# A change to a kernel

A Trainium2 kernel in Tile. Each change is traced through the code before it is run; then its result is given, and at the end why.

## The inputs

From the reference program:

~~~python
D_MODEL = 1024
BATCH = 1
SEQ = 512
DEPTH = 2
MEM_TOKENS = 256
GRID_W = 64
A_HEADS = 4
A_HEAD_DIM = D_MODEL // 8
A_WIDTH = A_HEADS * A_HEAD_DIM
A_CONV = 5
A_CHUNK = 128
B_HEADS = 8
B_HEAD_DIM = D_MODEL // 16
B_WIDTH = B_HEADS * B_HEAD_DIM
NA_ROWS = 8
NA_COLS = 16
C_HEADS = 8
C_HEAD_DIM = D_MODEL // 16
C_WIDTH = C_HEADS * 2 * C_HEAD_DIM
Q_BLOCK = 128
X_HEADS = 4
X_HEAD_DIM = D_MODEL // X_HEADS
FFN_HIDDEN = -(-8 * D_MODEL // (3 * 256)) * 256
ROPE_THETA = 10000.0
LN_EPS = 1e-5
DEEPNORM_ALPHA = (2 * DEPTH) ** 0.25
DEEPNORM_BETA = (8 * DEPTH) ** -0.25
N_EVEN = (DEPTH + 1) // 2
N_ODD = DEPTH // 2
EVEN_IN = 4 * A_WIDTH + 4 * A_HEADS + 3 * B_WIDTH
STATE_NEG = -1e30
HALF = D_MODEL // 2
HGRN_HEADS = 4
HGRN_DIM = HALF // HGRN_HEADS
HGRN_CHUNK = 64
FOX_HEADS = 8
FOX_DIM = HALF // FOX_HEADS
LRU_WIDTH = HALF
LRU_BLOCKS = 8
LRU_BLOCK_DIM = LRU_WIDTH // LRU_BLOCKS
LRU_C = 8.0
CONV_WIDTH = 4
SB_HEADS = 8
SB_DIM = HALF // SB_HEADS
EPS = 1e-5
def setup_inputs(seed=0):
    out = dict(first_inputs(seed))
    for name, value in second_inputs(seed + 1).items():
        if name != "x":
            out[name + "_2"] = value
    return out
def setup_inputs(seed=0):
    import zlib
    import numpy as np
    out = dict(_drawn_inputs(seed))
    spreads = {}
    factors = {'even_rpb': 25.489,
     'odd_lambda': 8.0,
     'odd_subln_g': 8.0,
     'ev_fox_bf_2': 64.0,
     'hgrn_lb_2': 5.585,
     'ev_hgrn_norm_g_2': 33.103,
     'od_conv_b_2': 3.782,
     'od_gate_a_b_2': 63.76,
     'od_gate_x_b_2': 22.004}
    for name, (base, spread) in spreads.items():
        noise = np.random.default_rng([zlib.crc32(name.encode()), seed]).standard_normal(out[name].shape)
        drawn = base * np.exp(spread * noise) if base else spread * noise
        out[name] = __import__('jax').numpy.asarray(drawn.astype(out[name].dtype))
    for name, factor in factors.items():
        out[name] = (out[name] * factor).astype(out[name].dtype)
    return out
~~~

## The kernel

This version passes the check below. Parts that the changes do not touch are left out, as marked.

~~~python
import math
from contextlib import ExitStack
import numpy as np
import concourse.bass as bass
from concourse import mybir
F32 = mybir.dt.float32
F32R = mybir.dt.float32r
U8 = mybir.dt.uint8
AF = mybir.ActivationFunctionType
ALU = mybir.AluOpType
AX = mybir.AxisListType
PSUM = bass.MemoryType.PSUM
P = 128
S = 512
D = 1024
KT = 8
MEM = 256
FF = 2816
FT = FF // P
DN_ALPHA = (2 * 2) ** 0.25
LN_EPS = 1e-5
LAM_INIT = 0.8 - 0.6 * math.exp(-0.3 * 1)
FPARTS = (8, 7, 7)
NEG = -1e30
LEVELS = (64, 32, 16, 8, 4, 2, 1)
def _blocks_a(w):
    k, n = w.shape
    return np.ascontiguousarray(
        w.reshape(k // P, P, n // P, P).transpose(2, 1, 0, 3)
    ).reshape(n // P, P, k)
def _blocks_b(w):
    k, n = w.shape
    nb = n // 512
    return np.ascontiguousarray(
        w.reshape(k // 256, 2, P, nb, 512).transpose(3, 0, 2, 1, 4)
    ).reshape(nb * (k // 256), P, 1024)
def _cols(v):
    return np.ascontiguousarray(v.reshape(-1, P).T)
# ... lines 39 to 67 left out
    nb = np.zeros((8, P, 3, 256), np.float32)
    for kind, (qc0, kcol) in enumerate(NA_KINDS()):
# ... lines 70 to 82 left out
        kv = f["mem_wkv"][l]
# ... lines 84 to 86 left out
    def ffn(pre, gu, dn):
        a = _blocks_a(gu)
        o[pre + "_gu"] = a
        off = 0
        for n, t in enumerate(FPARTS):
            o[f"{pre}_d{n}"] = _blocks_a(dn[off * P : (off + t) * P])
            off += t
# ... lines 94 to 96 left out
    lnp = [(f["ln_g"][l, j], f["ln_b"][l, j]) for l in range(2) for j in range(3)]
# ... lines 98 to 121 left out
    def diag_pairs(g):
        r = np.zeros((4, P, P), np.float32)
        for n in range(8):
            s = 64 * (n % 2)
            r[n // 2, s : s + 64, s : s + 64] = g[n]
        return np.ascontiguousarray(r.transpose(1, 0, 2)).reshape(P, 512)
# ... lines 128 to 136 left out
def NA_KINDS():
    edge = np.concatenate([np.arange(8), np.arange(56, 64)])
    left = np.concatenate([edge, np.arange(8, 24)])
    mid = np.arange(8, 40)
    right = np.concatenate([np.arange(40, 56), edge])
    return ((0, left), (16, mid), (48, right))
# ... lines 143 to 156 left out
    for kind, (qc0, kcol) in enumerate(NA_KINDS()):
# ... lines 158 to 172 left out
        right = (t // h) % 2
# ... lines 174 to 179 left out
class Prog:
    def __init__(self, ctx, tc, a):
        self.tc, self.nc, self.a = tc, tc.nc, a
        nc = tc.nc
        self.cp = ctx.enter_context(tc.tile_pool(name="cst", bufs=1))
        self.st = ctx.enter_context(tc.tile_pool(name="state", bufs=1))
        self.wp = ctx.enter_context(tc.tile_pool(name="wts", bufs=4))
        self.ps = ctx.enter_context(tc.tile_pool(name="ps", bufs=4, space=PSUM))
        st = self.st
        self.XF = [st.tile([P, S], F32, name=f"xf{k}") for k in range(KT)]
        self.XH = [st.tile([P, S], F32R, name=f"xh{k}") for k in range(KT)]
        self.XL = [st.tile([P, S], F32R, name=f"xl{k}") for k in range(KT)]
        self.AO = [st.tile([P, S], F32, name=f"ao{k}") for k in range(KT)]
        cp = self.cp
        def load(name, shape, src):
            t = cp.tile(shape, F32, name="k_" + name)
            nc.gpsimd.dma_start(out=t, in_=src)
            return t
# ... lines 198 to 203 left out
        self.lnp = load("lnp", [P, 160], a["lnp"])
        rt = cp.tile([P, 4 * P], F32R, name="k_r")
# ... lines 206 to 210 left out
        ones = cp.tile([P, 3 * P], F32, name="k_ones")
        nc.vector.memset(ones[:, 0:P], 1.0 / D)
        nc.vector.memset(ones[:, P : 2 * P], 1.0 / P)
        nc.vector.memset(ones[:, 2 * P : 3 * P], -1.0)
        self.ones_d, self.ones_p = ones[:, 0:P], ones[:, P : 2 * P]
        nr = cp.tile([P, P], F32R, name="k_nr")
        nc.vector.tensor_copy(nr, ones[:, 2 * P : 3 * P])
        self.mones_r = nr
        cc = cp.tile([P, 4], F32, name="k_cc")
        nc.vector.memset(cc[:, 0:1], LN_EPS)
        nc.vector.memset(cc[:, 1:2], 1.0)
        self.eps, self.one = cc[:, 0:1], cc[:, 1:2]
        self.kv = {}
    def mm(self, tag="mm"):
        return self.ps.tile([P, S], F32, name="p_" + tag, tag=tag, bufs={"mm": 2, "sc": 4, "tp": 2}[tag])
    def four(self):
        return [self.mm("mm"), self.mm("mm"), self.mm("tp"), self.mm("tp")]
    def split(self, hi, lo, src, scale=1.0):
        nc = self.nc
        nc.scalar.activation(hi, src, AF.Copy, scale=scale)
        if scale == 1.0:
            nc.vector.tensor_tensor(lo, src, hi.bitcast(F32), ALU.subtract)
        else:
            nc.vector.scalar_tensor_tensor(lo, src, scale, hi.bitcast(F32), ALU.mult, ALU.subtract)
    def mm3(self, out, w, x, start, stop):
        nc = self.nc
        (wh, wl), (xh, xl) = w, x
        nc.tensor.matmul(out, wh, xh, start=start, stop=False)
        nc.tensor.matmul(out, wh, xl, start=False, stop=False)
        nc.tensor.matmul(out, wl, xh, start=False, stop=stop)
    def fetch(self, src, n=1024):
        nc = self.nc
        raw = self.wp.tile([P, 1024], F32, name="w_raw", tag="w_raw", bufs=3)
        hi = self.wp.tile([P, 1024], F32R, name="w_hi", tag="w_hi", bufs=4)
        lo = self.wp.tile([P, 1024], F32R, name="w_lo", tag="w_lo", bufs=4)
        nc.sync.dma_start(out=raw[:, :n], in_=src)
        self.split(hi[:, :n], lo[:, :n], raw[:, :n])
        return hi, lo
    def block_a(self, w, ps, xh, xl, c0=0, c1=S, kts=None):
        n = len(xh)
        for k in range(n):
            ws = slice(k * P, (k + 1) * P)
            self.mm3(ps[:, c0:c1], (w[0][:, ws], w[1][:, ws]), (xh[k][:, c0:c1], xl[k][:, c0:c1]), k == 0, k == n - 1)
    def proj_a(self, src, evac, halves=False, tags=("mm",)):
        nb = len(src)
        if not halves:
            for n, s in enumerate(src):
                w = self.fetch(s)
                ps = self.mm(tags[n % len(tags)])
                self.block_a(w, ps, self.XH, self.XL)
                evac(n, ps, 0, S)
            return
        ws = [self.fetch(s) for s in src]
        pss = self.four()[:nb]
        for c0 in (0, 256):
            for n in range(nb):
                self.block_a(ws[n], pss[n], self.XH, self.XL, c0, c0 + 256)
                evac(n, pss[n], c0, c0 + 256)
    def proj_b(self, src, lhs, ntile, evac):
        pss = self.four()[:ntile]
        for j in range(4):
            w = self.fetch(src[j])
            for t in range(ntile):
                for i in range(2):
                    k = 2 * j + i
                    ws = slice(i * 512, (i + 1) * 512)
                    self.mm3(pss[t], lhs(k, t), (w[0][:, ws], w[1][:, ws]), k == 0, k == 7)
        for t in range(ntile):
            evac(t, pss[t])
    def x_tile(self, k, t):
        c = slice(t * P, (t + 1) * P)
        return self.XH[k][:, c], self.XL[k][:, c]
    def add_partial(self, m, ps, first):
        nc = self.nc
        if first:
            nc.vector.scalar_tensor_tensor(self.XF[m], self.XF[m], DN_ALPHA, ps, ALU.mult, ALU.add)
        else:
            nc.vector.tensor_tensor(self.XF[m], self.XF[m], ps, ALU.add)
    def close_sublayer(self, src, hs, ls, first, ln, last=False):
        nc, tc = self.nc, self.tc
        n = len(hs)
        g0 = ln * 16
        with tc.tile_pool(name="ln", bufs=2, reuse_waits="tile") as lp:
            def statistics(c, sm, sq):
                st = self.mm("tp")
                nc.tensor.matmul(st[:, 0:256], self.ones_d, sm, start=True, stop=True)
                nc.tensor.matmul(st[:, 256:512], self.ones_d, sq, start=True, stop=True)
                r = lp.tile([P, 256], F32, name="ln_r", tag="ln_r")
                mu = lp.tile([P, 256], F32, name="ln_m", tag="ln_m")
                nc.scalar.activation(r, st[:, 0:256], AF.Square)
                nc.scalar.activation(mu, st[:, 0:256], AF.Copy)
                nc.vector.tensor_tensor(r, st[:, 256:512], r, ALU.subtract)
                nc.vector.tensor_scalar(r, r, 0.0, None, ALU.max)
                nc.scalar.activation(r, r, AF.Ln, bias=self.eps)
                nc.scalar.activation(r, r, AF.Exp, scale=-0.5)
                return mu, r
            def norm(m, c, mu, r, eng):
                g, b = self.lnp[:, g0 + m : g0 + m + 1], self.lnp[:, g0 + 8 + m : g0 + 9 + m]
                t = lp.tile([P, 256], F32, name="ln_t", tag="ln_t", bufs=8)
                eng.tensor_tensor(t, self.XF[m][:, c], mu, ALU.subtract)
                nc.vector.scalar_tensor_tensor(t, t, g, r, ALU.mult, ALU.mult)
                if not last:
                    nc.scalar.activation(self.XH[m][:, c], t, AF.Identity, bias=b)
                    nc.vector.scalar_tensor_tensor(
                        self.XL[m][:, c], t, b, self.XH[m][:, c].bitcast(F32), ALU.add, ALU.subtract
                    )
                return lambda: nc.scalar.activation(self.XF[m][:, c], t, AF.Identity, bias=b)
            held, stats = {}, None
            for half in range(2):
                c = slice(half * 256, half * 256 + 256)
                order = list(range(8)) if half == 0 else list(range(7, -1, -1))
                sm = lp.tile([P, 256], F32, name="ln_s", tag="ln_s")
                sq = lp.tile([P, 256], F32, name="ln_q", tag="ln_q")
                prev = None
                for at, m in enumerate(order):
                    w = held.get(m) if half == 1 and at < 4 else None
                    if w is None:
                        w = self.fetch(src[m], n * P)
                    held[m] = w
                    ps = self.mm(("mm", "sc")[at % 2])
                    self.block_a(w, ps, hs, ls, half * 256, half * 256 + 256)
                    if first:
                        nc.vector.scalar_tensor_tensor(
                            self.XF[m][:, c], self.XF[m][:, c], DN_ALPHA, ps[:, c], ALU.mult, ALU.add
                        )
                    else:
                        nc.vector.tensor_tensor(self.XF[m][:, c], self.XF[m][:, c], ps[:, c], ALU.add)
                    x2 = lp.tile([P, 256], F32, name="ln_x2", tag="ln_x2", bufs=3)
                    nc.scalar.activation(x2, self.XF[m][:, c], AF.Square)
                    eng = nc.vector if at == 7 else nc.gpsimd
                    if at == 1:
                        eng.tensor_tensor(sm, self.XF[order[0]][:, c], self.XF[m][:, c], ALU.add)
                        eng.tensor_tensor(sq, prev, x2, ALU.add)
                    elif at > 1:
                        eng.tensor_tensor(sm, sm, self.XF[m][:, c], ALU.add)
                        eng.tensor_tensor(sq, sq, x2, ALU.add)
                    prev = x2
                    if half == 1:
                        norm(at, slice(0, 256), *stats, nc.vector)()
                stats = statistics(c, sm, sq)
            rest = [norm(m, c, *stats, nc.gpsimd if m in (2, 5) else nc.vector) for m in range(8)]
            for f in rest:
                f()
    def close_mixer(self, src, ln):
        for k in range(KT):
            self.split(self.XH[k], self.XL[k], self.AO[k])
        self.close_sublayer(src, self.XH, self.XL, True, ln)
    def ffn(self, pre, ln, last=False):
        nc, tc, a = self.nc, self.tc, self.a
        with tc.tile_pool(name="ffn", bufs=2, reuse_waits="tile") as fp:
            off = 0
            for part, nt in enumerate(FPARTS):
                hs, ls = [], []
                for t in range(nt):
                    hs.append(fp.tile([P, S], F32R, name="f_h", tag="f_h", bufs=11))
                    ls.append(fp.tile([P, S], F32R, name="f_l", tag="f_l", bufs=11))
                def evac(n, ps, c0, c1, keep={}):
                    t = n // 2
                    c = slice(c0, c1)
                    if n % 2 == 0:
                        s = fp.tile([P, S], F32, name="f_s", tag="f_s", bufs=3)
                        nc.scalar.activation(s[:, c], ps[:, c], AF.Silu)
                        keep[t, c0] = s
                    else:
                        s = keep.pop((t, c0))
                        nc.vector.tensor_tensor(s[:, c], s[:, c], ps[:, c], ALU.mult)
                        self.split(hs[t][:, c], ls[t][:, c], s[:, c])
                src = []
                for t in range(nt):
                    src += [a[pre + "_gu"][off + t], a[pre + "_gu"][FT + off + t]]
                if part == 0:
                    self.proj_a(src[:4], evac, halves=True)
                    self.proj_a(src[4:], lambda n, ps, c0, c1: evac(n + 4, ps, c0, c1), tags=("mm", "sc"))
                else:
                    self.proj_a(src, evac, tags=("mm", "sc"))
                off += nt
                d = a[f"{pre}_d{part}"]
                if part < len(FPARTS) - 1:
                    for m in range(8):
                        w = self.fetch(d[m], nt * P)
                        ps = self.mm(("mm", "sc")[m % 2])
                        self.block_a(w, ps, hs, ls)
                        self.add_partial(m, ps, part == 0)
                else:
                    self.close_sublayer([d[m] for m in range(8)], hs, ls, False, ln, last)
    def mem_kv(self, l, pool):
        nc, tc, a = self.nc, self.tc, self.a
        w = a[f"w_x{l}"]
        kh = [pool.tile([P, MEM], F32R, name=f"m_kh{m}", tag=f"m_kh{m}", bufs=1) for m in range(8)]
        kl = [pool.tile([P, MEM], F32R, name=f"m_kl{m}", tag=f"m_kl{m}", bufs=1) for m in range(8)]
        v = [pool.tile([P, D], F32, name=f"m_v{t}", tag=f"m_v{t}", bufs=1) for t in range(2)]
        with tc.tile_pool(name="mem", bufs=1, side="right") as mp:
            mh, ml = [], []
            for k in range(KT):
                r = mp.tile([P, MEM], F32, name="mm_r", tag="mm_r", bufs=3)
                nc.sync.dma_start(out=r, in_=a["memT"][k])
                mh.append(mp.tile([P, MEM], F32R, name=f"mm_h{k}"))
                ml.append(mp.tile([P, MEM], F32R, name=f"mm_l{k}"))
                self.split(mh[k], ml[k], r)
            for m in range(8):
                wb = self.fetch(w[m])
                ps = self.mm()
                self.block_a(wb, ps, mh, ml, 0, MEM)
                self.split(kh[m], kl[m], ps[:, :MEM])
            for nb in range(2):
                def evac(t, ps, nb=nb):
                    nc.vector.tensor_copy(v[t][:, nb * 512 : nb * 512 + 512], ps)
                self.proj_b(
                    w[8 + 4 * nb : 12 + 4 * nb],
                    lambda k, t: (mh[k][:, t * P : t * P + P], ml[k][:, t * P : t * P + P]),
                    2,
                    evac,
                )
        self.kv[l] = (kh, kl, v)
    def normalise(self, p, rs, n):
        nc = self.nc
        nc.vector.reciprocal(rs, rs)
        for t in range(n):
            nc.vector.tensor_scalar(p[:, t, :], p[:, t, :], rs[:, t : t + 1], None, ALU.mult)
    def cross(self, l, ln):
        nc, tc, a = self.nc, self.tc, self.a
        w = a[f"w_x{l}"]
        kh, kl, v = self.kv[l]
        with tc.tile_pool(name="xa", bufs=2, reuse_waits="tile") as xp:
            for h in range(4):
                qh = [xp.tile([P, S], F32R, name="x_qh", tag=f"x_qh{j}") for j in range(2)]
                ql = [xp.tile([P, S], F32R, name="x_ql", tag=f"x_ql{j}") for j in range(2)]
                def evac(n, ps, c0, c1):
                    self.split(qh[n][:, c0:c1], ql[n][:, c0:c1], ps[:, c0:c1], scale=1.0 / 16)
                self.proj_a([w[16 + 2 * h], w[17 + 2 * h]], evac, halves=(h == 0))
                p = xp.tile([P, 4, MEM], F32, name="x_p", tag="x_p")
                st = xp.tile([P, 8], F32, name="x_st", tag="x_st")
                for t in range(4):
                    if t % 2 == 0:
                        ps = self.mm("sc")
                    o = ps[:, (t % 2) * MEM : (t % 2) * MEM + MEM]
                    ts = slice(t * P, t * P + P)
                    for j in range(2):
                        m = 2 * h + j
                        self.mm3(o, (qh[j][:, ts], ql[j][:, ts]), (kh[m], kl[m]), j == 0, j == 1)
                    nc.vector.tensor_reduce(st[:, t : t + 1], o, AX.X, ALU.max, negate=True)
                    nc.scalar.activation(
                        p[:, t, :], o, AF.Exp, bias=st[:, t : t + 1], accum_out=st[:, 4 + t : 5 + t]
                    )
                self.normalise(p, st[:, 4:8], 4)
                pt = []
                for j in range(2):
                    ps = self.mm("tp")
                    for t in range(4):
                        nc.tensor.transpose(ps[:, t * P : t * P + P], p[:, t, j * P : j * P + P], self.ident)
                    pj = xp.tile([P, S], F32, name="x_pt", tag=f"x_pt{j}")
                    if j == 0:
                        nc.scalar.activation(pj, ps, AF.Copy)
                    else:
                        nc.vector.tensor_copy(pj, ps)
                    pt.append(pj)
                for j in range(2):
                    ps = self.mm("sc")
                    f0 = h * 256 + j * P
                    for t in range(2):
                        nc.tensor.matmul(ps, v[t][:, f0 : f0 + P], pt[t], start=t == 0, stop=t == 1)
                    if j == 0:
                        nc.scalar.activation(self.AO[2 * h + j], ps, AF.Copy)
                    else:
                        nc.vector.tensor_copy(self.AO[2 * h + j], ps)
        self.close_mixer([w[24 + m] for m in range(8)], ln)
    def load_x(self):
        nc = self.nc
        for k in range(KT):
            nc.sync.dma_start(out=self.XF[k], in_=self.a["xT"][k])
            self.split(self.XH[k], self.XL[k], self.XF[k])
    def even1(self):
        with self.tc.tile_pool(name="mlt", bufs=1, side="right") as tp:
            self.mlstm(tp)
            self.neighbour()
    def even1_close(self):
        self.close_mixer([self.a["w_e1"][29 + m] for m in range(8)], 0)
    def conv_taps(self, out, xp, w, taps, bias=None):
        nc = self.nc
        if bias is None:
            nc.vector.tensor_scalar(out, xp[:, 0:S], w[0], None, ALU.mult)
        else:
            nc.vector.tensor_scalar(out, xp[:, 0:S], w[0], bias, ALU.mult, ALU.add)
        for j in range(1, taps):
            nc.vector.scalar_tensor_tensor(out, xp[:, j : j + S], w[j], out, ALU.mult, ALU.add)
    def mlstm(self, tp):
        nc, tc, a = self.nc, self.tc, self.a
        w = a["w_e1"]
        with ExitStack() as ctx:
            mp = ctx.enter_context(tc.tile_pool(name="ml", bufs=2, reuse_waits="tile"))
            dp = ctx.enter_context(tc.tile_pool(name="mld", bufs=1, space=bass.MemoryType.DRAM))
            cw = mp.tile([P, 40], F32, name="cw", bufs=1)
            nc.gpsimd.dma_start(out=cw, in_=a["conv_w"])
            gb = mp.tile([P, 1], F32, name="gb", bufs=1)
            nc.gpsimd.dma_start(out=gb, in_=a["gate_b"])
            ocol = mp.tile([P, 164], F32, name="ocol", bufs=1)
            nc.vector.memset(ocol, 0.0)
            nc.vector.memset(ocol[:, 36:37], 1.0)
            li = tp.tile([64, S], F32, name="li", bufs=1)
            lf = mp.tile([64, S], F32, name="lf", bufs=1)
            fl = tp.tile([64, S], F32, name="fl", bufs=1)
            def first(n, ps, c0, c1):
                c = slice(c0, c1)
                if n == 0:
                    nc.scalar.activation(li[:, c], ps[0:64, c], AF.Identity, bias=gb[0:64])
                    nc.scalar.activation(lf[:, c], ps[64:128, c], AF.Identity, bias=gb[64:128])
                else:
                    nc.scalar.activation(self.AO[n - 1][:, c], ps[:, c], AF.Sigmoid)
            self.proj_a([w[0], w[9], w[10], w[11]], first, halves=True)
            self.proj_a([w[12]], lambda n, ps, c0, c1: first(4, ps, c0, c1))
            v = [mp.tile([P, S], F32, name=f"av{t}", tag=f"av{t}", bufs=1) for t in range(4)]
# ... lines 522 to 534 left out
            mmd = dp.tile([4, 2, S], F32, name="mmd")
# ... lines 536 to 540 left out
            ucol = mp.tile([P, 4, 64], F32, name="ucol", bufs=1)
# ... lines 542 to 544 left out
            for h in range(4):
                parts = []
                for n, blk in enumerate((w[1 + h], w[5 + h])):
                    xp = mp.tile([P, S + 4], F32, name="xp", tag="xp")
# ... lines 549 to 551 left out
                    ac = mp.tile([P, S], F32, name="ac", tag="ac", bufs=1)
# ... lines 553 to 555 left out
                    hi = mp.tile([P, S], F32R, name="qk_h", tag=f"qk_h{n}")
                    lo = mp.tile([P, S], F32R, name="qk_l", tag=f"qk_l{n}")
# ... lines 558 to 560 left out
                mmb = mp.tile([P, 2, S], F32, name="mmb", tag="mmb")
                nc.gpsimd.dma_start(out=mmb, in_=mmd[h : h + 1].to_broadcast([P, 2, S]))
                mmx = mp.tile([P, 2, S], F32, name="mmx", tag="mmx", bufs=1)
# ... lines 564 to 571 left out
                for i in range(4):
# ... lines 573 to 576 left out
                    e = mp.tile([P, 640], F32, name="e", tag="e")
# ... lines 578 to 584 left out
                    g = mp.tile([P, 640], F32, name="g", tag="g", bufs=5)
# ... lines 586 to 589 left out
                for d in range(2):
# ... lines 591 to 605 left out
                    ns = tp.tile([P, S], F32, name="num", tag=f"num{h}{d}", bufs=1)
# ... lines 607 to 611 left out
            rcd = dp.tile([4, 2, S], F32, name="rcd")
            nc.gpsimd.dma_start(out=rcd[:, 0, :], in_=fl[0:4])
            nc.gpsimd.dma_start(out=rcd[:, 1, :], in_=fl[32:36])
            for h in range(4):
                rb = tp.tile([P, 2, S], F32, name="rb", tag="rb", bufs=2)
# ... lines 617 to 622 left out
    def neighbour(self):
        nc, tc, a = self.nc, self.tc, self.a
        w = a["w_e1"]
        def cr(t):
            return t.rearrange("p (r c) -> p c r", r=8)
        with tc.tile_pool(name="na", bufs=2, reuse_waits="tile") as np_:
            mask = np_.tile([P, 768], F32, name="na_m", bufs=1)
            nc.gpsimd.dma_start(out=mask, in_=a["c_na"])
            qz = [[np_.tile([P, S], F32R, name=f"nq{b}{j}", bufs=1) for j in range(4)] for b in range(2)]
# ... lines 632 to 635 left out
            for pr in range(4):
                q4 = qz[pr % 2]
                def evq(_, ps, c0, c1):
                    for hh in range(2):
                        r = slice(64 * hh, 64 * hh + 64)
                        hi, lo = q4[2 * hh][r], q4[2 * hh + 1][r]
                        self.split(hi.rearrange("p (c r) -> p c r", r=8), lo.rearrange("p (c r) -> p c r", r=8), cr(ps[r]), scale=0.125)
                self.proj_a([w[13 + pr]], evq)
                kh = np_.tile([P, 640], F32R, name="nkh", tag="nkh")
                kl = np_.tile([P, 640], F32R, name="nkl", tag="nkl")
                def key_order(ps):
                    g = cr(ps)
                    return (
                        (slice(0, 64), g[:, 0:8]),
                        (slice(64, 128), g[:, 56:64]),
                        (slice(128, 512), g[:, 8:56]),
                    )
                def evk(_, ps, c0, c1):
                    for dst, src in key_order(ps):
                        self.split(
                            kh[:, dst].rearrange("p (c r) -> p c r", r=8),
                            kl[:, dst].rearrange("p (c r) -> p c r", r=8),
                            src,
                        )
                    nc.vector.tensor_copy(kh[:, 512:640], kh[:, 0:128])
                    nc.vector.tensor_copy(kl[:, 512:640], kl[:, 0:128])
                self.proj_a([w[17 + pr]], evk)
                vt = np_.tile([P, S], F32, name="nvt", tag="nvt", bufs=1)
                v = np_.tile([P, 4, P], F32, name="nv", tag="nv")
                def evv(_, ps, c0, c1):
                    for dst, src in key_order(ps):
                        nc.scalar.activation(vt[:, dst].rearrange("p (c r) -> p c r", r=8), src, AF.Copy)
                    tp = self.mm("tp")
                    for t in range(4):
                        nc.tensor.transpose(tp[:, t * P : t * P + P], vt[:, t * P : t * P + P], self.ident)
                    nc.vector.tensor_copy(v.rearrange("p t f -> p (t f)"), tp)
                self.proj_a([w[21 + pr]], evv)
                tabs = []
                for hh in range(2):
                    h = 2 * pr + hh
                    bias = np_.tile([P, 768], F32, name="na_b", tag="na_b")
                    nc.gpsimd.dma_start(out=bias, in_=a["na_bias"][h])
                    nc.gpsimd.tensor_tensor(bias, bias, mask, ALU.add)
                    p = np_.tile([P, 4, 256], F32, name="na_p", tag="na_p")
                    st = np_.tile([P, 8], F32, name="na_st", tag="na_st")
# ... lines 681 to 705 left out
                    ta = np_.tile([P, S], F32, name="na_ta", tag="na_ta")
                    tb = np_.tile([P, S], F32, name="na_tb", tag="na_tb")
# ... lines 708 to 720 left out
    def zero_padded(self, pool, name):
        nc = self.nc
        sets = []
        for b in range(2):
            ts = [pool.tile([P, S], F32R, name=f"{name}{b}{j}", bufs=1) for j in range(4)]
            for j in range(4):
                r = slice(64, 128) if j < 2 else slice(0, 64)
                nc.vector.tensor_scalar(ts[j][r], self.XF[0][r], 0.0, None, ALU.mult)
            sets.append(ts)
        return sets
    def rms_rows(self, pool, o, g, out, gate=None):
        nc = self.nc
        x2 = pool.tile([P, S], F32, name="rms_x", tag="rms_x", bufs=1)
        nc.scalar.activation(x2, o, AF.Square)
        ps = self.mm("tp")
        nc.tensor.matmul(ps, self.ones_p, x2, start=True, stop=True)
        nc.scalar.activation(x2, ps, AF.Ln, bias=self.eps)
        nc.scalar.activation(x2, x2, AF.Exp, scale=-0.5)
        nc.vector.scalar_tensor_tensor(out, o, g, x2, ALU.mult, ALU.mult)
        if gate is not None:
            nc.vector.tensor_tensor(out, out, gate, ALU.mult)
    def odd1(self):
        nc, tc, a = self.nc, self.tc, self.a
        w = a["w_o1"]
        with tc.tile_pool(name="da", bufs=2, reuse_waits="tile") as dp:
            rope = dp.tile([P, 2 * S], F32, name="rope", bufs=1)
            nc.gpsimd.dma_start(out=rope, in_=a["c_rope"])
            cos, sin = rope[:, 0:S], rope[:, S : 2 * S]
            lp = dp.tile([P, 4, 64], F32, name="lp", bufs=1)
            nc.gpsimd.dma_start(out=lp.rearrange("p a b -> p (a b)"), in_=a["lam_p"].to_broadcast([P, 256]))
            g = dp.tile([P, 1], F32, name="sg", bufs=1)
            nc.gpsimd.dma_start(out=g, in_=a["subln"])
            nc.vector.tensor_scalar(g, g, 1.0 - LAM_INIT, None, ALU.mult)
            ls = dp.tile([P, 4], F32, name="ls", bufs=1)
            for j in range(2):
                nc.vector.tensor_tensor_reduce(
                    lp[:, 2 * j], lp[:, 2 * j], lp[:, 2 * j + 1], 1.0, 0.0, ALU.mult, ALU.add, ls[:, j : j + 1]
                )
            nc.scalar.activation(ls[:, 2:4], ls[:, 0:2], AF.Exp)
            wt = dp.tile([P, 4, 2], F32, name="wt", bufs=1)
            nc.vector.memset(wt, 1.0)
            nc.vector.tensor_tensor(ls[:, 0:1], ls[:, 3:4], ls[:, 2:3], ALU.subtract)
            nc.vector.tensor_scalar(
                wt[:, :, 1:2], wt[:, :, 1:2], -LAM_INIT, ls[:, 0:1], ALU.mult, ALU.add
            )
            v = [dp.tile([P, D], F32, name=f"dv{t}", bufs=1) for t in range(4)]
            qz = self.zero_padded(dp, "dq")
            for nb in range(2):
                def evac(t, ps, nb=nb):
                    nc.scalar.activation(v[t][:, nb * 512 : nb * 512 + 512], ps, AF.Copy)
                self.proj_b(w[16 + 4 * nb : 20 + 4 * nb], self.x_tile, 4, evac)
            def rotate(_, ps, c0, c1):
                t = dp.tile([P, S], F32, name="r_t", tag="r_t")
                nc.scalar.activation(t, ps, AF.Copy)
                sw = dp.tile([P, S], F32, name="r_s", tag="r_s")
                for n in range(4):
                    r, r2 = slice(32 * n, 32 * n + 32), slice(32 * (n ^ 1), 32 * (n ^ 1) + 32)
                    nc.gpsimd.dma_start(out=sw[r], in_=t[r2])
                y = dp.tile([P, S], F32, name="r_y", tag="r_y")
                nc.vector.tensor_tensor(y, t, cos, ALU.mult)
                nc.gpsimd.tensor_tensor(sw, sw, sin, ALU.mult)
                nc.vector.tensor_tensor(y, y, sw, ALU.add)
                self.rot = y
            for h in range(8):
# ... lines 785 to 790 left out
                kh = dp.tile([P, S], F32R, name="dkh", tag="dkh")
                kl = dp.tile([P, S], F32R, name="dkl", tag="dkl")
                self.split(kh, kl, self.rot)
                pt = dp.tile([P, 4, S], F32, name="d_pt", tag="d_pt")
                for t in range(4):
                    ts = slice(t * P, t * P + P)
                    st = dp.tile([P, 6], F32, name="d_st", tag="d_st", bufs=4)
                    pc = []
                    for c in range(2):
# ... lines 800 to 802 left out
                        p = dp.tile([P, S], F32, name="d_p", tag="d_p", bufs=4)
# ... lines 804 to 820 left out
                self.rms_rows(dp, po, g, self.AO[h])
    def odd1_close(self):
        self.close_mixer([self.a["w_o1"][24 + m] for m in range(8)], 3)
    def even2(self):
        self.hgrn()
        self.fox()
    def even2_close(self):
        self.close_mixer([self.a["w_e2"][29 + m] for m in range(8)], 6)
    def hgrn(self):
        nc, tc, a = self.nc, self.tc, self.a
        w = a["w_e2"]
        with tc.tile_pool(name="hg", bufs=2, reuse_waits="tile") as hp:
            lv = hp.tile([P, len(LEVELS), P], U8, name="lv", bufs=1)
            lvf = hp.tile([P, len(LEVELS) * P], F32, name="lvf", bufs=1)
            nc.gpsimd.dma_start(out=lvf, in_=a["c_lv"])
            nc.vector.tensor_copy(lv.rearrange("p n t -> p (n t)"), lvf)
            rs = hp.tile([P, S], F32, name="rs", bufs=1)
            nc.gpsimd.dma_start(out=rs, in_=a["c_rs"])
            g = hp.tile([P, 1], F32, name="hgg", bufs=1)
            nc.gpsimd.dma_start(out=g, in_=a["hg_g"])
            lw = hp.tile([P, 4, 3], F32, name="lw", bufs=1)
            nc.gpsimd.dma_start(out=lw.rearrange("p h r -> p (h r)"), in_=a["lb_w"])
            lm = hp.tile([P, 4, 4], F32, name="lm", bufs=1)
# ... lines 844 to 851 left out
            ks = [hp.tile([P, S], F32, name=f"hk{h}", bufs=1) for h in range(4)]
            bs = [hp.tile([P, S], F32, name=f"hb{h}", bufs=1) for h in range(4)]
            qs = [hp.tile([P, S], F32, name=f"hq{h}", bufs=1) for h in range(4)]
            def evf(h, ps, c0, c1):
                c = slice(c0, c1)
                nc.scalar.activation(bs[h][:, c], ps[:, c], AF.Sigmoid)
                nc.scalar.activation(ks[h][:, c], ps[:, c], AF.Sigmoid, scale=-1.0)
# ... lines 859 to 864 left out
            v = [hp.tile([P, S], F32, name=f"hv{t}", bufs=1) for t in range(4)]
# ... lines 866 to 868 left out
            )
            def halves(t, h):
                x = t.rearrange("p (n s h) -> p n s h", s=2, h=h)
                return x[:, :, 0], x[:, :, 1]
            def factors(b, q, k, h):
                n = S // (2 * h)
                bl, br = halves(b, h)
                d = hp.tile([P, S], F32, name="h_d", tag="h_d")
                x = hp.tile([P, S], F32, name="h_x", tag="h_x", bufs=3)
# ... lines 878 to 890 left out
            for h in range(4):
                q, k, b = qs[h], ks[h], bs[h]
                sc = hp.tile([P, 4, 640], F32, name="h_sc", tag="h_sc")
                diag = sc[:, :, 0:P]
                def square(x, y):
                    ps = self.mm("sc")
                    for c in range(4):
                        cs = slice(c * P, c * P + P)
                        nc.tensor.matmul(ps[:, cs], x[:, cs], y[:, cs], start=True, stop=True)
                    return ps.rearrange("p (c t) -> p c t", c=4)
# ... lines 901 to 925 left out
                t = hp.tile([P, S], F32, name="h_o", tag="h_o", bufs=1)
                self.rms_rows(hp, po, g, t)
                nc.vector.tensor_tensor(self.AO[h], self.AO[h], t, ALU.mult)
    def neg_log_sigmoid(self, t, tmp):
        nc = self.nc
        nc.scalar.activation(tmp, t, AF.Abs)
        nc.scalar.activation(tmp, tmp, AF.Exp, scale=-1.0)
        nc.scalar.activation(tmp, tmp, AF.Ln, bias=self.one[0 : t.shape[0]])
        nc.vector.tensor_scalar(t, t, 0.0, None, ALU.min)
        nc.vector.tensor_tensor(t, tmp, t, ALU.subtract)
    def fox(self):
        nc, tc, a = self.nc, self.tc, self.a
        w = a["w_e2"]
        with ExitStack() as ctx:
            fp = ctx.enter_context(tc.tile_pool(name="fx", bufs=2, reuse_waits="tile"))
            dp = ctx.enter_context(tc.tile_pool(name="fxd", bufs=1, space=bass.MemoryType.DRAM))
            fb = fp.tile([P, 1], F32, name="fb", bufs=1)
            nc.gpsimd.dma_start(out=fb, in_=a["fox_b"])
            z = fp.tile([32, S], F32, name="fz", bufs=1)
            zt = fp.tile([32, S], F32, name="fzt", bufs=1)
# ... lines 946 to 948 left out
            cd = dp.tile([8, S], F32, name="fcd")
            nc.gpsimd.dma_start(out=cd, in_=zt[0:8])
            v = [fp.tile([P, S], F32, name=f"fv{t}", bufs=1) for t in range(4)]
            self.proj_b(w[25:29], self.x_tile, 4, lambda t, ps: nc.vector.tensor_copy(v[t], ps))
            qz = self.zero_padded(fp, "fq")
            for pr in range(4):
                q4 = qz[pr % 2]
                def evq(_, ps, c0, c1):
                    for hh in range(2):
                        r = slice(64 * hh, 64 * hh + 64)
                        self.split(q4[2 * hh][r], q4[2 * hh + 1][r], ps[r], scale=0.125)
                self.proj_a([w[12 + pr]], evq)
                kh = fp.tile([P, S], F32R, name="fkh", tag="fkh")
                kl = fp.tile([P, S], F32R, name="fkl", tag="fkl")
                self.proj_a([w[16 + pr]], lambda n, ps, c0, c1: self.split(kh, kl, ps))
                pts = []
                for hh in range(2):
                    h = 2 * pr + hh
                    cb = fp.tile([P, S], F32, name="f_cb", tag="f_cb")
                    nc.gpsimd.dma_start(out=cb, in_=cd[h : h + 1].to_broadcast([P, S]))
                    st = fp.tile([P, 8], F32, name="f_st", tag="f_st")
                    pp = []
                    for t in range(4):
# ... lines 972 to 975 left out
                        p = fp.tile([P, n], F32, name=f"f_p{t}", tag=f"f_p{t}")
# ... lines 977 to 984 left out
                    pt = fp.tile([P, 1280], F32, name="f_pt", tag="f_pt")
# ... lines 986 to 1004 left out
    def odd2(self):
        self.lru()
        self.stick()
    def odd2_close(self):
        self.close_mixer([self.a["w_o2"][20 + m] for m in range(8)], 8)
    def lru(self):
        nc, tc, a = self.nc, self.tc, self.a
        w = a["w_o2"]
        with tc.tile_pool(name="lr", bufs=2, reuse_waits="tile") as lp:
            wg = lp.tile([P, 1024], F32, name="wg", bufs=1)
            nc.gpsimd.dma_start(out=wg, in_=a["lru_w"])
            vec = lp.tile([P, 32], F32, name="vec", bufs=1)
            nc.gpsimd.dma_start(out=vec, in_=a["lru_v"])
            lam = vec[:, 28:32]
            sp = lp.tile([P, 8], F32, name="sp", bufs=1)
# ... lines 1020 to 1027 left out
            for n in range(4):
                xp = lp.tile([P, S + 4], F32, name=f"lxp{n}", bufs=1)
# ... lines 1030 to 1041 left out
            for n in range(4):
                xc = lp.tile([P, S], F32, name=f"lxc{n}", bufs=1)
                self.conv_taps(xc, xps[n], [vec[:, 4 * n + j : 4 * n + j + 1] for j in range(4)], 4, vec[:, 16 + n : 17 + n])
                xcs.append(xc)
                for k, dst in enumerate((rr, ii)):
                    ps = self.mm("sc")
                    nc.tensor.matmul(ps, wg[:, (4 * k + n) * P : (4 * k + n + 1) * P], xc, start=True, stop=True)
                    t = lp.tile([P, S], F32, name=f"lri{k}{n}", bufs=1)
                    nc.scalar.activation(t, ps, AF.Sigmoid, bias=vec[:, 20 + 4 * k + n : 21 + 4 * k + n])
                    dst.append(t)
            for n in range(4):
# ... lines 1053 to 1056 left out
                a2 = lp.tile([P, S], F32, name="la2", tag="la2")
# ... lines 1058 to 1065 left out
    def stick(self):
        nc, tc, a = self.nc, self.tc, self.a
        w = a["w_o2"]
        with tc.tile_pool(name="sb", bufs=2, reuse_waits="tile") as sp_:
            v = [sp_.tile([P, S], F32, name=f"sv{t}", bufs=1) for t in range(4)]
            self.proj_b(w[16:20], self.x_tile, 4, lambda t, ps: nc.vector.tensor_copy(v[t], ps))
            qz = self.zero_padded(sp_, "sq")
            for pr in range(4):
                q4 = qz[pr % 2]
                def evq(_, ps, c0, c1):
                    for hh in range(2):
                        r = slice(64 * hh, 64 * hh + 64)
                        self.split(q4[2 * hh][r], q4[2 * hh + 1][r], ps[r], scale=0.125)
                self.proj_a([w[8 + pr]], evq)
                kh = sp_.tile([P, S], F32R, name="skh", tag="skh")
                kl = sp_.tile([P, S], F32R, name="skl", tag="skl")
                self.proj_a([w[12 + pr]], lambda n, ps, c0, c1: self.split(kh, kl, ps))
                ws = []
                for hh in range(2):
                    parts = {}
                    ws.append({})
                    for i in (3, 2, 1, 0):
# ... lines 1088 to 1091 left out
                        t = sp_.tile([P, n], F32, name="s_t", tag="s_t", padded_shape=[P, S])
                        zs = sp_.tile([P, n], F32, name=f"s_z{i}", tag=f"s_z{i}", bufs=3)
# ... lines 1094 to 1100 left out
                        hi = sp_.tile([P, n], F32R, name=f"s_h{i}", tag=f"s_h{i}")
                        lo = sp_.tile([P, n], F32R, name=f"s_l{i}", tag=f"s_l{i}")
# ... lines 1103 to 1121 left out
def place_tables(nc):
    from concourse import hw_specs
    sets = [(n, fs) for n, (_, fs) in enumerate(hw_specs.get_activation_tables("trn2").items())]
    for b in nc.cur_f.blocks:
        acts = [i for i in b.instructions if isinstance(i, mybir.InstActivation)]
        at, now, out = 0, None, []
        for i in b.instructions:
            if isinstance(i, mybir.InstActivation):
                if now is None or i.func not in now[1]:
# ... lines 1131 to 1136 left out
                    now = left[0]
                    out.append(
                        mybir.InstLoadActFuncSet(
                            name=nc.get_next_instruction_name(), engine=i.engine, act_func_set_id=now[0], ins=[], outs=[]
                        )
                    )
                at += 1
            out.append(i)
        if acts:
            b.instructions = out
def program(ctx, tc, a):
    p = Prog(ctx, tc, a)
    p.load_x()
    for l in range(2):
        (p.even1, p.odd1)[l]()
        with tc.tile_pool(name=f"kv{l}", bufs=1, side="right") as kp:
            (p.even1_close, p.odd1_close)[l]()
            p.mem_kv(l, kp)
            p.cross(l, 3 * l + 1)
        p.ffn(f"f{l}", 3 * l + 2)
    for l in range(2):
        (p.even2, p.odd2)[l]()
        (p.even2_close, p.odd2_close)[l]()
        p.ffn(f"f{l + 2}", 7 + 2 * l, last=l == 1)
    for k in range(KT):
        tc.nc.sync.dma_start(out=a["out"][k], in_=p.XF[k])
def kernel(**inputs):
    import concourse.bacc as bacc
    import concourse.tile as tile
    from concourse.bass_utils import run_bass_kernel_spmd
    nc = bacc.Bacc("TRN2", target_bir_lowering=False, num_devices=1)
    arrays, args = {}, {}
    for name, v in layout(inputs).items():
        arrays["in_" + name] = v
        args[name] = nc.dram_tensor("in_" + name, v.shape, mybir.dt.from_np(v.dtype), kind="ExternalInput").ap()
    args["out"] = nc.dram_tensor("out_x", (KT, P, S), F32, kind="ExternalOutput").ap()
# ... lines 1173 to 1179 left out
~~~

## The check

Each version is built for the chip and then run in the instruction-level simulator with its race detector on. The run must end, and the outputs must be finite and agree with the reference within bounds. A version can fail by a data race, a semaphore race, a deadlock, NaN or inf, wrong values, a read of memory that it has not written, or a refusal by the build. The simulator fills memory that was never written with NaN and refuses most reads of bytes that still belong to an earlier tile. Tile gives a tile its slot at its first write; tiles of one tag take their slots in the order in which the code first writes them, while other ready work may be reordered; a deadlock over slots is found when the kernel is built. The race detector takes semaphore waits and drains, with what follows from them, as order. Queue order serves between TensorE's matmuls and transposes, except in the row-tile case below; on another engine it does not order a compute instruction's write after an earlier compute instruction's read, whatever the distance. It also counts as data races, when nothing orders them, two engines on one PSUM bank and 32-partition quadrant, reads included; two matmuls from different row tiles of one tiling mode into one bank and quadrant; and two Pool instructions in which different Q7 cores both read or both write the same 16 partitions, the cores being counted from each operand's start partition. A wait on an engine's compute instruction covers its earlier compute instructions. Most reads of SBUF or PSUM bytes last written under another tensor's name are refused, padding included.

## Change 1, to the kernel above

~~~diff
--- before.py
+++ after.py
@@ -221,6 +221,7 @@
         nc.vector.memset(cc[:, 1:2], 1.0)
         self.eps, self.one = cc[:, 0:1], cc[:, 1:2]
         self.kv = {}
+        self.pending = []
     def mm(self, tag="mm"):
         return self.ps.tile([P, S], F32, name="p_" + tag, tag=tag, bufs={"mm": 2, "sc": 4, "tp": 2}[tag])
     def four(self):
@@ -263,9 +264,15 @@
         ws = [self.fetch(s) for s in src]
         pss = self.four()[:nb]
         for c0 in (0, 256):
+            if c0:
+                self.settle()
             for n in range(nb):
                 self.block_a(ws[n], pss[n], self.XH, self.XL, c0, c0 + 256)
                 evac(n, pss[n], c0, c0 + 256)
+    def settle(self):
+        for f in self.pending:
+            f()
+        self.pending = []
     def proj_b(self, src, lhs, ntile, evac):
         pss = self.four()[:ntile]
         for j in range(4):
@@ -290,67 +297,80 @@
         nc, tc = self.nc, self.tc
         n = len(hs)
         g0 = ln * 16
-        with tc.tile_pool(name="ln", bufs=2, reuse_waits="tile") as lp:
-            def statistics(c, sm, sq):
-                st = self.mm("tp")
-                nc.tensor.matmul(st[:, 0:256], self.ones_d, sm, start=True, stop=True)
-                nc.tensor.matmul(st[:, 256:512], self.ones_d, sq, start=True, stop=True)
-                r = lp.tile([P, 256], F32, name="ln_r", tag="ln_r")
-                mu = lp.tile([P, 256], F32, name="ln_m", tag="ln_m")
-                nc.scalar.activation(r, st[:, 0:256], AF.Square)
-                nc.scalar.activation(mu, st[:, 0:256], AF.Copy)
-                nc.vector.tensor_tensor(r, st[:, 256:512], r, ALU.subtract)
-                nc.vector.tensor_scalar(r, r, 0.0, None, ALU.max)
-                nc.scalar.activation(r, r, AF.Ln, bias=self.eps)
-                nc.scalar.activation(r, r, AF.Exp, scale=-0.5)
-                return mu, r
-            def norm(m, c, mu, r, eng):
-                g, b = self.lnp[:, g0 + m : g0 + m + 1], self.lnp[:, g0 + 8 + m : g0 + 9 + m]
-                t = lp.tile([P, 256], F32, name="ln_t", tag="ln_t", bufs=8)
-                eng.tensor_tensor(t, self.XF[m][:, c], mu, ALU.subtract)
-                nc.vector.scalar_tensor_tensor(t, t, g, r, ALU.mult, ALU.mult)
-                if not last:
-                    nc.scalar.activation(self.XH[m][:, c], t, AF.Identity, bias=b)
+        scope = ExitStack()
+        lp = scope.enter_context(tc.tile_pool(name="ln", bufs=2, side="right", reuse_waits="tile"))
+        def statistics(c, sm, sq):
+            st = self.mm("tp")
+            nc.tensor.matmul(st[:, 0:256], self.ones_d, sm, start=True, stop=True)
+            nc.tensor.matmul(st[:, 256:512], self.ones_d, sq, start=True, stop=True)
+            r = lp.tile([P, 256], F32, name="ln_r", tag="ln_r")
+            mu = lp.tile([P, 256], F32, name="ln_m", tag="ln_m")
+            nc.scalar.activation(r, st[:, 0:256], AF.Square)
+            nc.scalar.activation(mu, st[:, 0:256], AF.Copy)
+            nc.vector.tensor_tensor(r, st[:, 256:512], r, ALU.subtract)
+            nc.vector.tensor_scalar(r, r, 0.0, None, ALU.max)
+            nc.scalar.activation(r, r, AF.Ln, bias=self.eps)
+            nc.scalar.activation(r, r, AF.Exp, scale=-0.5)
+            return mu, r
+        def norm(m, c, mu, r, eng, eng2=None):
+            g, b = self.lnp[:, g0 + m : g0 + m + 1], self.lnp[:, g0 + 8 + m : g0 + 9 + m]
+            t = lp.tile([P, 256], F32, name="ln_t", tag="ln_t", bufs=8)
+            eng.tensor_tensor(t, self.XF[m][:, c], mu, ALU.subtract)
+            nc.vector.scalar_tensor_tensor(t, t, g, r, ALU.mult, ALU.mult)
+            xh, xl, xf = (x[m][:, c] for x in (self.XH, self.XL, self.XF))
+            def whole():
+                nc.scalar.activation(xf, t, AF.Identity, bias=b)
+            if last:
+                return whole
+            nc.scalar.activation(xh, t, AF.Identity, bias=b)
+            if eng2 is None:
+                nc.vector.scalar_tensor_tensor(xl, t, b, xh.bitcast(F32), ALU.add, ALU.subtract)
+                return whole
+            whole()
+            eng2.tensor_tensor(xl, xf, xh.bitcast(F32), ALU.subtract)
+            return lambda: None
+        held, stats = {}, None
+        for half in range(2):
+            c = slice(half * 256, half * 256 + 256)
+            order = list(range(8)) if half == 0 else list(range(7, -1, -1))
+            sm = lp.tile([P, 256], F32, name="ln_s", tag="ln_s")
+            sq = lp.tile([P, 256], F32, name="ln_q", tag="ln_q")
+            prev = None
+            for at, m in enumerate(order):
+                w = held.get(m) if half == 1 and at < 4 else None
+                if w is None:
+                    w = self.fetch(src[m], n * P)
+                held[m] = w
+                ps = self.mm(("mm", "sc")[at % 2])
+                self.block_a(w, ps, hs, ls, half * 256, half * 256 + 256)
+                if first:
                     nc.vector.scalar_tensor_tensor(
-                        self.XL[m][:, c], t, b, self.XH[m][:, c].bitcast(F32), ALU.add, ALU.subtract
+                        self.XF[m][:, c], self.XF[m][:, c], DN_ALPHA, ps[:, c], ALU.mult, ALU.add
                     )
-                return lambda: nc.scalar.activation(self.XF[m][:, c], t, AF.Identity, bias=b)
-            held, stats = {}, None
-            for half in range(2):
-                c = slice(half * 256, half * 256 + 256)
-                order = list(range(8)) if half == 0 else list(range(7, -1, -1))
-                sm = lp.tile([P, 256], F32, name="ln_s", tag="ln_s")
-                sq = lp.tile([P, 256], F32, name="ln_q", tag="ln_q")
-                prev = None
-                for at, m in enumerate(order):
-                    w = held.get(m) if half == 1 and at < 4 else None
-                    if w is None:
-                        w = self.fetch(src[m], n * P)
-                    held[m] = w
-                    ps = self.mm(("mm", "sc")[at % 2])
-                    self.block_a(w, ps, hs, ls, half * 256, half * 256 + 256)
-                    if first:
-                        nc.vector.scalar_tensor_tensor(
-                            self.XF[m][:, c], self.XF[m][:, c], DN_ALPHA, ps[:, c], ALU.mult, ALU.add
-                        )
-                    else:
-                        nc.vector.tensor_tensor(self.XF[m][:, c], self.XF[m][:, c], ps[:, c], ALU.add)
-                    x2 = lp.tile([P, 256], F32, name="ln_x2", tag="ln_x2", bufs=3)
-                    nc.scalar.activation(x2, self.XF[m][:, c], AF.Square)
-                    eng = nc.vector if at == 7 else nc.gpsimd
-                    if at == 1:
-                        eng.tensor_tensor(sm, self.XF[order[0]][:, c], self.XF[m][:, c], ALU.add)
-                        eng.tensor_tensor(sq, prev, x2, ALU.add)
-                    elif at > 1:
-                        eng.tensor_tensor(sm, sm, self.XF[m][:, c], ALU.add)
-                        eng.tensor_tensor(sq, sq, x2, ALU.add)
-                    prev = x2
-                    if half == 1:
-                        norm(at, slice(0, 256), *stats, nc.vector)()
-                stats = statistics(c, sm, sq)
-            rest = [norm(m, c, *stats, nc.gpsimd if m in (2, 5) else nc.vector) for m in range(8)]
+                else:
+                    nc.vector.tensor_tensor(self.XF[m][:, c], self.XF[m][:, c], ps[:, c], ALU.add)
+                x2 = lp.tile([P, 256], F32, name="ln_x2", tag="ln_x2", bufs=3)
+                nc.scalar.activation(x2, self.XF[m][:, c], AF.Square)
+                eng = nc.vector if at == 7 else nc.gpsimd
+                if at == 1:
+                    eng.tensor_tensor(sm, self.XF[order[0]][:, c], self.XF[m][:, c], ALU.add)
+                    eng.tensor_tensor(sq, prev, x2, ALU.add)
+                elif at > 1:
+                    eng.tensor_tensor(sm, sm, self.XF[m][:, c], ALU.add)
+                    eng.tensor_tensor(sq, sq, x2, ALU.add)
+                prev = x2
+                if half == 1:
+                    norm(at, slice(0, 256), *stats, nc.vector)()
+            stats = statistics(c, sm, sq)
+        def finish():
+            rest = [norm(m, c, *stats, (nc.vector, nc.gpsimd)[m % 2], (None, nc.gpsimd)[m % 2]) for m in range(8)]
             for f in rest:
                 f()
+            scope.close()
+        if last:
+            finish()
+        else:
+            self.pending.append(finish)
     def close_mixer(self, src, ln):
         for k in range(KT):
             self.split(self.XH[k], self.XL[k], self.AO[k])
@@ -1149,10 +1169,12 @@
     p.load_x()
     for l in range(2):
         (p.even1, p.odd1)[l]()
-        with tc.tile_pool(name=f"kv{l}", bufs=1, side="right") as kp:
-            (p.even1_close, p.odd1_close)[l]()
-            p.mem_kv(l, kp)
-            p.cross(l, 3 * l + 1)
+        kv = ExitStack()
+        kp = kv.enter_context(tc.tile_pool(name=f"kv{l}", bufs=1, side="right"))
+        (p.even1_close, p.odd1_close)[l]()
+        p.mem_kv(l, kp)
+        p.cross(l, 3 * l + 1)
+        p.pending.append(kv.close)
         p.ffn(f"f{l}", 3 * l + 2)
     for l in range(2):
         (p.even2, p.odd2)[l]()
~~~

### Trace

1. The diff, hunk by hunk.
 - `__init__`: adds the Python list `self.pending`.
 - `proj_a` with `halves=True`: calls `self.settle()` before the columns 256:512 pass; `settle` runs and empties the list.
 - `close_sublayer`: pool "ln" moves to `side="right"` inside an `ExitStack`. The last eight `norm` calls (columns 256:512 of XF, XH, XL) and `scope.close()` go into `finish`, which is deferred unless `last`.
 - `norm`: new `eng2` path; odd m takes `xl = xf - xh` on `nc.gpsimd`.
 - `program`: pool `kv{l}` is closed through `pending`, after any queued `finish`.

2. Operands of the new path. `eng2.tensor_tensor(xl, xf, xh.bitcast(F32), ALU.subtract)` has three SBUF operands of [128, 256]. The Trainium skill's GPSIMD page bars that engine from PSUM only, and nothing here is PSUM. `whole()` writes `xf` on ScalarE before `xl` reads it, both through named tiles, so Tile generates the wait. All operands start at partition 0. Each core works on its own 16 partitions. For odd m, `return lambda: None` avoids a second write of `xf`. This place is sound.

3. First deferral, l = 0. `even1_close` opens "ln" on the right above `kv0` and queues `finish`. Does `mem_kv` read XH? Its `block_a` takes `mh, ml`, and its `proj_b` lambda also takes `mh[k], ml[k]`, so it does not. Its right-hand pool "mem" opens and closes above "ln". Then `cross` with h = 0 has `halves=(h == 0)`. Pass c0 = 0 reads XH columns 0:256, already written by the `norm(at, slice(0, 256), ...)` calls. At c0 = 256 `settle` writes columns 256:512 before they are read, and "ln" closes as the top of the right side. That use is covered.

4. Second deferral, l = 0. The `close_mixer` in `cross` queues `finish`, and `program` appends `kv.close`. `ffn` part 0 runs `self.proj_a(src[:4], evac, halves=True)`. The c0 = 256 step runs `finish` (closing "ln") and then `kv.close`. The order is right: ln above kv. `add_partial` on XF comes later in code, so it takes normalised XF.

5. Space at that point, in bytes per partition.
 - State: 32 × 2048 = 65536.
 - Weights: 3 × 4096 + 8 × 4096 = 45056.
 - Printed constants: lnp 640, k_r 2048, ones 1536, nr 512, cc padded 32, together 4768.
 - These three make 115360.
 - ffn: 22 × 2048 + 3 × 2048 = 51200.
 - kv: 16 × 1024 + 2 × 4096 = 24576.
 - ln: ln_r, ln_m, ln_s, ln_q at 2 × 1024 each = 8192; ln_t 8192; ln_x2 3072; together 19456.
 - Total 210592. The SBUF page gives 224 − 16 ≈ 208 KiB usable. That leaves about 2,200 for the constants in the left-out `__init__` lines, which cannot be summed. Tight and undecided.

6. Third deferral: `ffn("f0")` ends with `close_sublayer(..., ln, last)` and last = False, so `finish` is queued and "ln" stays open on the right. The next call is `odd1`. Who settles there? After `qz = self.zero_padded(dp, "dq")` the printed code goes straight to `self.proj_b(w[16 + 4 * nb : 20 + 4 * nb], self.x_tile, 4, evac)`. `proj_b` has no `settle`. Its lhs for t = 2 is XH columns 256:384 and for t = 3 columns 384:512. The last code writing those is the `finish` settled in f0's first projection, so they hold f0's input, not its output. `v[2]` and `v[3]` would be computed from stale but finite values.

7. Could the left-out lines of `odd1` settle later? They fall after `proj_b`, so they cannot repair `v`. `rotate` ignores c0 and c1 and copies the whole `ps`. A `halves=True` call with it would read PSUM columns not yet written, so its projections are not of that kind. On the printed lines nothing settles before `odd1_close`.

8. What stays allocated during `odd1`? "ln" (19456) is alive on the right while "da" fills the left. Printed "da" tiles:
 - rope 4096, lp 1024;
 - dv 4 × 4096 = 16384;
 - dq 8 × 2048 = 16384;
 - r_t, r_s, r_y 3 × 2 × 2048 = 12288;
 - dkh, dkl 8192;
 - d_pt 2 × 8192 = 16384;
 - d_p 4 × 2048 = 8192;
 - rms_x 2048.

 The sum is 84992, with the small tiles sg, ls, wt, d_st left out. Adding 115360 and 19456 gives 219808, against about 212,800. That is over by about 7,000 before any left-out tile is counted. Without "ln" the figure is 200352, which fits.

9. Is the limit used in step 8 consistent with a kernel that builds? The mlstm phase gives a check.
 - ml printed: cw 160, gb 32, ocol 672, lf 2048, av 8192, ucol 1024, xp 4160, ac 2048, qk 16384, mmb 8192, mmx 4096, e 5120, g 12800, together 64928.
 - mlt: li and fl 4096, num 16384, rb 8192, together 28672.
 - With 115360 this is 208960, below about 212,800.

 So the budget and the passing code agree, and `odd1` with "ln" open lies clearly above.

10. Pool order, had space sufficed. `kv1` would open on the right above f0's "ln", and `odd1_close` would open another "ln" above that. The first `settle` in `cross` would run f0's `finish` first and close the bottom pool while `kv1` and the newer "ln" are still open. That is out of stack order; whether the builder objects is not shown. `finish` would also normalise XF columns that `odd1_close` had already updated.

11. Remaining places. `even2` begins with `hgrn`, whose projection calls are left out, and `lru` is likewise partly left out; no claim is made about them. The final `ffn` uses last = True and finishes at once.

12. Weighing. The root is one omission: `odd1` starts with `proj_b`, which does not settle. It leaves stale XH columns (wrong values at run time) and an open "ln" pool beside "da" (no space at build). The build comes first, and its overflow does not depend on a schedule. The expected outcome is a refusal for lack of SBUF space; if the space were found, wrong values would follow.

Verdict before the run: the build refuses it (chance of passing: 4 in 100).

### Result

The version was refused by the build.

~~~text
ValueError: Not enough space for pool "ffn" with 50 kb per partition, max_allocated=0 in MemoryType.SB. There was 48.6875 kb per partition left
  Pool allocated at kernel.py:380
  line 1195, in kernel: with tile.TileContext(nc) as tc, ExitStack() as ctx:
~~~

## Trying a fix

The message says "ffn" asks for 50 kb, 51200 bytes as step 5 counts, with 48.6875 kb, 49856 bytes, left: 1344 short. At f0 the right side holds kv0, 24576, under the "ln" that `cross` opened, 19456, because `p.pending.append(kv.close)` delays release until inside "ffn". Constants in left-out lines likely take the remaining room. The keys and values have no use after the head loop, so a repair should close kv before `close_mixer` opens "ln"; closing it later would break stack order. The same deferral slips after f0's `ffn`: `odd1` starts with `proj_b`, which never settles, reads stale XH and cannot fit "da" beside "ln". `hgrn` and `lru` are partly unseen, so `program` should settle before each of these mixers.

~~~diff
--- before.py
+++ after.py
@@ -448,5 +448,5 @@
         for t in range(n):
             nc.vector.tensor_scalar(p[:, t, :], p[:, t, :], rs[:, t : t + 1], None, ALU.mult)
-    def cross(self, l, ln):
+    def cross(self, l, ln, release):
         nc, tc, a = self.nc, self.tc, self.a
         w = a[f"w_x{l}"]
@@ -494,4 +494,5 @@
                     else:
                         nc.vector.tensor_copy(self.AO[2 * h + j], ps)
+        release()
         self.close_mixer([w[24 + m] for m in range(8)], ln)
     def load_x(self):
@@ -1174,11 +1175,12 @@
         (p.even1_close, p.odd1_close)[l]()
         p.mem_kv(l, kp)
-        p.cross(l, 3 * l + 1)
-        p.pending.append(kv.close)
+        p.cross(l, 3 * l + 1, kv.close)
         p.ffn(f"f{l}", 3 * l + 2)
+        p.settle()
     for l in range(2):
         (p.even2, p.odd2)[l]()
         (p.even2_close, p.odd2_close)[l]()
         p.ffn(f"f{l + 2}", 7 + 2 * l, last=l == 1)
+        p.settle()
     for k in range(KT):
         tc.nc.sync.dma_start(out=a["out"][k], in_=p.XF[k])
~~~

Closing kv first returns 24576 bytes against a shortage of 1344, and the right side still closes in stack order, since `cross` has already settled the older "ln". Settling after `ffn` gives `odd1`, `even2` and `odd2` finished XH and no open "ln"; deferral into `cross` and `ffn` stays. The remaining risks are the reuse of kv's bytes by "ln" and the untested Pool subtraction into F32R. Neither shows a fault on the printed lines. Chance of passing: 86 in 100.

The patched version passed the check.

The run confirms that all pools fit and the outputs agree, though not on a chip. The patch cures the fault. It no longer carries `finish` past f0, f1 and f2, and keeps the other deferrals of `finish`. After f0 the printed lines of `odd1` require that; whether `hgrn` and `lru` do rests on left-out lines, and no run tested the `p.settle()` hunks alone. "closing it later would break stack order" is false for the failing code: `kv.close` ran after `finish`, in order.

## Why change 1 failed

A pool's reservation must fit beside every pool still open when it opens, and a deferred close keeps its bytes; this follows from the build's message and the code. Before the change both `with` blocks, for "ln" and for `kv{l}`, ended before `p.ffn` was called. The `self.settle()` that closed them came only inside a projection, after "ffn" had opened.

On a chip. The build refuses this version, so no program exists and nothing reaches a chip.

The trace in hindsight. The verdict of a refusal for space was right, but step 12 placed it at the wrong pool: it calls "`odd1` starts with `proj_b`" the root, while the message names "ffn", whose first opening precedes `odd1`.

Step 5 had the likely site and the right sum, 210592, and left it "undecided" because constants are left out; the result settles that against the code.

Step 8's 84992 and 219808 recount correctly. With "ln" open, "da" would also exceed about 212,800 by about 7,000 or more; not run.

Steps 6 and 7 name stale XH columns 256:512 in `odd1`. That was not run either. The patched version settles after each `ffn`, so `proj_b` reads finished columns and "ln" is closed before "da" opens. Step 10's close order was not run, and the same settle removes it.

Step 11 left the projections of `hgrn` and `lru` open because their lines are left out. The patched version settles before both mixers, so neither needs them.

To carry over. When a change defers closing a pool, add its bytes to every pool opened before the deferred close runs, and check that the next one opens after that point or still fits; leave room for constants not in view.
